# A change to a kernel

A Trainium2 kernel in Tile. Each change is traced through the code before it is run; then its result is given, and at the end why.

## The reference

~~~python
import jax, jax.numpy as jnp
from jax import lax
import numpy as np
D_MODEL = 1024
BATCH = 1
SEQ = 1024
DEPTH = 1
ATT_HEAD_DIM = 64
ATT_HEADS = (D_MODEL // 2) // ATT_HEAD_DIM
ATT_W = ATT_HEADS * ATT_HEAD_DIM
IDX_HEADS = 4
IDX_DIM = 64
TOPK_MAX = 256
Q_BLOCK = 128
HG_KDIM = 128
HG_VDIM = 128
HG_HEADS = (D_MODEL // 2) // HG_VDIM
HG_W = HG_HEADS * HG_VDIM
HG_CHUNK = 64
MIX_W = ATT_W + HG_W
D_FF = 4 * D_MODEL
ROPE_THETA = 10000.0
ALPHA = (2.0 * DEPTH) ** 0.25
BETA = (8.0 * DEPTH) ** -0.25
LN_EPS = 1e-5
RMS_EPS = 1e-6
SPLIT_SIZES = (ATT_W, ATT_W, ATT_W,
               IDX_HEADS * IDX_DIM, IDX_DIM, IDX_HEADS,
               HG_HEADS * HG_KDIM, HG_HEADS * HG_KDIM,
               HG_W, HG_W)
N_IN_COLS = sum(SPLIT_SIZES)
kernel_name = "hymba_dsa_hgrn2_deepnorm"
def _split_points():
    pts, acc = [], 0
    for s in SPLIT_SIZES[:-1]:
        acc += s
        pts.append(acc)
    return pts
def layer_norm(x, g, b):
    xf = x.astype(jnp.float32)
    mu = jnp.mean(xf, axis=-1, keepdims=True)
    var = jnp.mean(jnp.square(xf - mu), axis=-1, keepdims=True)
    y = (xf - mu) * lax.rsqrt(var + LN_EPS) * g.astype(jnp.float32) + b.astype(jnp.float32)
    return y.astype(x.dtype)
def rope(x, pos):
    half = x.shape[-1] // 2
    inv = jnp.power(ROPE_THETA, -jnp.arange(half, dtype=jnp.float32) / half)
    ang = pos[:, None] * inv[None, :]
    cos = jnp.cos(ang)[None, :, None, :]
    sin = jnp.sin(ang)[None, :, None, :]
    xf = x.astype(jnp.float32)
    x1, x2 = xf[..., :half], xf[..., half:]
    return jnp.concatenate([x1 * cos - x2 * sin, x2 * cos + x1 * sin], axis=-1).astype(x.dtype)
def dsa_attention(q, k, v, iq, ik, iw):
    B, S, H, D = q.shape
    topk = min(TOPK_MAX, S // 4)
    n_blocks = S // Q_BLOCK
    kpos = jnp.arange(S, dtype=jnp.int32)
    bidx = jnp.arange(B, dtype=jnp.int32)[:, None, None]
    scale = D ** -0.5
    def block(i):
        start = i * Q_BLOCK
        qb = lax.dynamic_slice_in_dim(q, start, Q_BLOCK, axis=1)
        iqb = lax.dynamic_slice_in_dim(iq, start, Q_BLOCK, axis=1)
        iwb = lax.dynamic_slice_in_dim(iw, start, Q_BLOCK, axis=1)
        qpos = start + jnp.arange(Q_BLOCK, dtype=jnp.int32)
        logits = jnp.einsum('bqhd,bsd->bqhs', iqb, ik).astype(jnp.float32)
        score = jnp.einsum('bqh,bqhs->bqs', iwb.astype(jnp.float32), jax.nn.relu(logits))
        causal = kpos[None, :] <= qpos[:, None]
        score = jnp.where(causal[None], score, -jnp.inf)
        _, idx = lax.top_k(score, topk)
        valid = idx <= qpos[None, :, None]
        ks = k[bidx, idx]
        vs = v[bidx, idx]
        s = jnp.einsum('bqhd,bqkhd->bhqk', qb, ks).astype(jnp.float32) * scale
        s = jnp.where(valid[:, None], s, -jnp.inf)
        p = jax.nn.softmax(s, axis=-1).astype(v.dtype)
        return jnp.einsum('bhqk,bqkhd->bqhd', p, vs)
    out = lax.map(block, jnp.arange(n_blocks, dtype=jnp.int32))
    return out.transpose(1, 0, 2, 3, 4).reshape(B, S, H * D)
def hgrn2(q, f_logit, inp, gate, lb, norm_g):
    B, S, Hh, K = q.shape
    V = inp.shape[-1]
    C = HG_CHUNK
    N = S // C
    f = lb[None, None] + (1.0 - lb[None, None]) * jax.nn.sigmoid(f_logit.astype(jnp.float32))
    logf = jnp.log(f)
    kk = 1.0 - f
    def chunks(a):
        return a.reshape(B, N, C, Hh, a.shape[-1]).transpose(1, 0, 3, 2, 4)
    qc, kc, vc, lc = chunks(q.astype(jnp.float32)), chunks(kk), chunks(inp.astype(jnp.float32)), chunks(logf)
    tri = jnp.arange(C)[:, None] >= jnp.arange(C)[None, :]
    def step(state, xs):
        qh, kh, vh, lh = xs
        b = jnp.cumsum(lh, axis=-2)
        o_inter = jnp.einsum('bhck,bhkv->bhcv', qh * jnp.exp(b), state)
        diff = b[:, :, :, None, :] - b[:, :, None, :, :]
        decay = jnp.exp(jnp.where(tri[None, None, :, :, None], diff, -jnp.inf))
        a = jnp.einsum('bhtk,bhtsk,bhsk->bhts', qh, decay, kh)
        o = o_inter + jnp.einsum('bhts,bhsv->bhtv', a, vh)
        b_last = b[:, :, -1:, :]
        new_state = jnp.exp(b_last[:, :, 0, :])[..., None] * state + \
            jnp.einsum('bhsk,bhsv->bhkv', kh * jnp.exp(b_last - b), vh)
        return new_state, o
    s0 = jnp.zeros((B, Hh, K, V), jnp.float32)
    _, o = lax.scan(step, s0, (qc, kc, vc, lc))
    o = o.transpose(1, 0, 3, 2, 4).reshape(B, S, Hh, V)
    o = o * lax.rsqrt(jnp.mean(jnp.square(o), axis=-1, keepdims=True) + RMS_EPS) * norm_g.astype(jnp.float32)
    o = o * jax.nn.silu(gate.astype(jnp.float32))
    return o.reshape(B, S, Hh * V).astype(inp.dtype)
def setup_inputs(seed: int = 0) -> dict:
    key = jax.random.key(seed)
    ks = jax.random.split(key, 12)
    f32 = jnp.float32
    x = jax.random.normal(ks[0], (BATCH, SEQ, D_MODEL), f32)
    w_in = jax.random.normal(ks[1], (DEPTH, D_MODEL, N_IN_COLS), f32) * D_MODEL ** -0.5
    w_o = jax.random.normal(ks[2], (DEPTH, MIX_W, D_MODEL), f32) * (MIX_W ** -0.5 * BETA)
    lb_logits = jax.random.normal(ks[3], (DEPTH + 1, HG_HEADS, HG_KDIM), f32) * 0.5
    hg_norm_g = 1.0 + 0.02 * jax.random.normal(ks[4], (DEPTH, HG_HEADS, HG_VDIM), f32)
    ln1_g = 1.0 + 0.02 * jax.random.normal(ks[5], (DEPTH, D_MODEL), f32)
    ln1_b = 0.02 * jax.random.normal(ks[6], (DEPTH, D_MODEL), f32)
    w_up = jax.random.normal(ks[7], (DEPTH, D_MODEL, D_FF), f32) * D_MODEL ** -0.5
    w_down = jax.random.normal(ks[8], (DEPTH, D_FF, D_MODEL), f32) * (D_FF ** -0.5 * BETA)
    ln2_g = 1.0 + 0.02 * jax.random.normal(ks[9], (DEPTH, D_MODEL), f32)
    ln2_b = 0.02 * jax.random.normal(ks[10], (DEPTH, D_MODEL), f32)
    return {"x": x, "w_in": w_in, "w_o": w_o, "lb_logits": lb_logits, "hg_norm_g": hg_norm_g,
            "ln1_g": ln1_g, "ln1_b": ln1_b, "w_up": w_up, "w_down": w_down,
            "ln2_g": ln2_g, "ln2_b": ln2_b}
def reference(x, w_in, w_o, lb_logits, hg_norm_g, ln1_g, ln1_b, w_up, w_down, ln2_g, ln2_b):
    B, S, _ = x.shape
    pos = jnp.arange(S, dtype=jnp.float32)
    lower_bounds = jnp.cumsum(jax.nn.softmax(lb_logits.astype(jnp.float32), axis=0), axis=0)
    idx_w_scale = (IDX_HEADS ** -0.5) * (IDX_DIM ** -0.5)
    for l in range(DEPTH):
        proj = x @ w_in[l]
        q, k, v, iq, ik, iw, hq, hf, hi, hg = jnp.split(proj, _split_points(), axis=-1)
        q = rope(q.reshape(B, S, ATT_HEADS, ATT_HEAD_DIM), pos)
        k = rope(k.reshape(B, S, ATT_HEADS, ATT_HEAD_DIM), pos)
        v = v.reshape(B, S, ATT_HEADS, ATT_HEAD_DIM)
        iq = rope(iq.reshape(B, S, IDX_HEADS, IDX_DIM), pos)
        ik = rope(ik.reshape(B, S, 1, IDX_DIM), pos)[:, :, 0, :]
        att = dsa_attention(q, k, v, iq, ik, iw * idx_w_scale)
        hgo = hgrn2(hq.reshape(B, S, HG_HEADS, HG_KDIM),
                    hf.reshape(B, S, HG_HEADS, HG_KDIM),
                    hi.reshape(B, S, HG_HEADS, HG_VDIM),
                    hg.reshape(B, S, HG_HEADS, HG_VDIM),
                    lower_bounds[l], hg_norm_g[l])
        mix = jnp.concatenate([att, hgo], axis=-1) @ w_o[l]
        x = layer_norm(ALPHA * x + mix, ln1_g[l], ln1_b[l])
        h = jnp.square(jax.nn.relu(x @ w_up[l])) @ w_down[l]
        x = layer_norm(ALPHA * x + h, ln2_g[l], ln2_b[l])
    return x
_drawn_inputs = setup_inputs
def setup_inputs(seed=0):
    import zlib
    import numpy as np
    out = dict(_drawn_inputs(seed))
    spreads = {}
    factors = {}
    for name, (base, spread) in spreads.items():
        noise = np.random.default_rng([zlib.crc32(name.encode()), seed]).standard_normal(out[name].shape)
        drawn = base * np.exp(spread * noise) if base else spread * noise
        out[name] = __import__('jax').numpy.asarray(drawn.astype(out[name].dtype))
    for name, factor in factors.items():
        out[name] = (out[name] * factor).astype(out[name].dtype)
    return out
~~~

## The kernel

This version passes the check below.

~~~python
from contextlib import ExitStack
import concourse.bass as bass
import concourse.tile as tile
from concourse import mybir
from concourse._compat import with_exitstack
F32 = mybir.dt.float32
F32R = mybir.dt.float32r
I32 = mybir.dt.int32
U8 = mybir.dt.uint8
I8 = mybir.dt.int8
F16 = mybir.dt.float16
AF = mybir.ActivationFunctionType
OP = mybir.AluOpType
AX = mybir.AxisListType
PSUM = bass.MemoryType.PSUM
DRAM = bass.MemoryType.DRAM
S = 1024
DM = 1024
P = 128
NT = S // P
NK = DM // P
H = 8
HD = 64
IH = 4
GH = 4
DFF = 4096
TOPK = 256
ALPHA = 2.0 ** 0.25
LN_EPS = 1e-5
RMS_EPS = 1e-6
NEG = -1.0e30
OUTCAST = -1.0e38
HUGE = 3.0e38
CQ, CK, CV, CI, CHQ, CHF, CHI, CHG = 0, 512, 1024, 1536, 1860, 2372, 2884, 3396
NI = 324
TC = {"schedule_with_timeline_sim": True}
@with_exitstack
def layer(ctx, tc, x, w_in, w_o, lb_logits, hg_norm_g, ln1_g, ln1_b, w_up, w_down, ln2_g, ln2_b,
          rope_tab, turn_tab, ident_c, causal_c, level_c, block_c, out, probe=None):
    nc = tc.nc
    PE, ACT, DVE, POOL = nc.tensor, nc.scalar, nc.vector, nc.gpsimd
    def dma(dst, src):
        return nc.sync.dma_start(dst, src)
    def rows(ap, c0, c1, k0, nk):
        return ap[k0 * P:(k0 + nk) * P, c0:c1].rearrange("(a p) n -> p a n", p=P)
    def spread(ap, n):
        return bass.AP(tensor=ap.tensor, offset=ap.offset, ap=[[0, P], [1, n]])
    w_in, w_o, w_up, w_down, x = w_in[0], w_o[0], w_up[0], w_down[0], x[0]
    out = out[0]
    base = ctx.enter_context(tc.tile_pool(name="base", bufs=1))
    psum = ctx.enter_context(tc.tile_pool(name="psum", bufs=1, space=PSUM))
    dram = ctx.enter_context(tc.tile_pool(name="dram", bufs=1, space=DRAM))
    def bank(tag, bufs, shape=(P, 512), name="ps"):
        return psum.tile(list(shape), F32, name=name, tag=tag, bufs=bufs)
    def mm_bank(shape=(P, 512)):
        return bank("mm", 4, shape)
    def tr_bank(shape=(P, 4, P)):
        return bank("tr", 2, shape)
    def ou_bank(shape=(P, 512)):
        return bank("ou", 2, shape)
    ident = base.tile([P, P], F32, name="ident")
    dma(ident, ident_c)
    def xt_tile():
        return base.tile([P, 4, NK, P], F32R, name="xt", tag="xt", bufs=4)
    def split_out(hi, lo, src, eng=None):
        first = ACT.activation(hi, src, AF.Copy)
        (eng or DVE).tensor_tensor(lo, src, hi.bitcast(F32), op=OP.subtract)
        return first
    lo_count = [0]
    def weight(srcs, shape, pool_every=2, after=None, halves=False):
        raw = base.tile([P] + shape, F32, name="wraw", tag="wraw", bufs=3)
        off = 0
        for s in srcs:
            n = s.shape[-1]
            if len(shape) == 2:
                dma(raw[:, :, off:off + n], s)
            else:
                dma(raw[:, off:off + n], s)
            off += n
        w = base.tile([P, 2] + shape, F32R, name="w", tag="w", bufs=5)
        lo_count[0] += 1
        eng = POOL if pool_every and lo_count[0] % pool_every == 0 else DVE
        if halves:
            for a in range(shape[0]):
                hi, lo = [w[:, i, a].rearrange("p (x h d) -> p x h d", x=2, d=32) for i in range(2)]
                split_out(hi, lo, raw[:, a].rearrange("p (h x d) -> p x h d", x=2, d=32), eng)
            return w
        hi = split_out(w[:, 0], w[:, 1], raw, eng)
        if after is not None:
            tc.add_manual_dep(hi.ins, after.ins.name, mybir.DependencyInfo(
                mybir.DependencyClass.Sync, mybir.DependencyReason.DATA), reason="room for the attention")
        return w
    def mm3(ps, ah, al, bh, bl, first, last):
        PE.matmul(ps, ah, bh, start=first, stop=False)
        PE.matmul(ps, ah, bl, start=False, stop=False)
        PE.matmul(ps, al, bh, start=False, stop=last)
    XH = [xt_tile(), xt_tile()]
    XL = [xt_tile(), xt_tile()]
    es_x = ctx.enter_context(ExitStack())
    xp = es_x.enter_context(tc.tile_pool(name="xp", bufs=1, reuse_waits="tile"))
    for t in range(NT):
        xn = xp.tile([P, DM], F32, name="xn", bufs=8)
        dma(xn, x[t * P:(t + 1) * P, :])
        for g in range(2):
            ps = tr_bank()
            for i in range(4):
                PE.transpose(ps[:, i], xn[:, (4 * g + i) * P:(4 * g + i + 1) * P], ident)
            split_out(XH[t // 4][:, t % 4, 4 * g:4 * g + 4, :], XL[t // 4][:, t % 4, 4 * g:4 * g + 4, :], ps)
    es_x.close()
    es_s = ctx.enter_context(ExitStack())
    s_pool = es_s.enter_context(tc.tile_pool(name="s_pool", bufs=1, reuse_waits="tile"))
    score = [s_pool.tile([P, P * (3 + j)], F32, name=f"score{j}") for j in range(6)]
    causal = s_pool.tile([P, 2 * P], F32, name="causal")
    es_t = ctx.enter_context(ExitStack())
    tk = es_t.enter_context(tc.tile_pool(name="tk", bufs=1, reuse_waits="tile"))
    es_a0 = ctx.enter_context(ExitStack())
    a0 = es_a0.enter_context(tc.tile_pool(name="a0", bufs=1, reuse_waits="tile"))
    cs = a0.tile([P, NT, 3, 32], F32, name="cs")
    es_k = ctx.enter_context(ExitStack())
    kq = es_k.enter_context(tc.tile_pool(name="kq", bufs=1, reuse_waits="tile", side="right"))
    def natural(segs, evac):
        n = sum(b - a for a, b in segs)
        ws = [weight([rows(w_in, a, b, 2 * kp, 2) for a, b in segs], [2, n], 1) for kp in range(4)]
        for pr in range(4):
            ps = [mm_bank((P, n)) for _ in range(2)]
            for k in range(NK):
                w = ws[k // 2]
                for i in range(2):
                    t = 2 * pr + i
                    mm3(ps[i], XH[t // 4][:, t % 4, k, :], XL[t // 4][:, t % 4, k, :],
                        w[:, 0, k % 2, :], w[:, 1, k % 2, :], k == 0, k == NK - 1)
            for i in range(2):
                evac(2 * pr + i, ps[i])
            yield
    def turned(c0, dst):
        ws = [weight([rows(w_in, c0, c0 + 512, 2 * kp, 2)], [2, 512], 1, halves=True) for kp in range(4)]
        for g in range(2):
            for i in range(2):
                ps = [mm_bank() for _ in range(2)]
                for k in range(NK):
                    w = ws[k // 2]
                    for b in range(2):
                        sl = slice((2 * b + g) * P, (2 * b + g + 1) * P)
                        mm3(ps[b].rearrange("p (t n) -> p t n", t=4), w[:, 0, k % 2, sl], w[:, 1, k % 2, sl],
                            XH[i][:, :, k, :], XL[i][:, :, k, :], k == 0, k == NK - 1)
                n = slice(i * 512, (i + 1) * 512)
                for b in range(2):
                    u = kq.tile([P, 512], F32, name="ru", bufs=2)
                    v = kq.tile([P, 512], F32, name="rv", bufs=2)
                    DVE.tensor_tensor(u, ps[b], tab[:, 0, n], op=OP.mult)
                    DVE.tensor_tensor(v, ps[1 - b], tab[:, 1, n], op=OP.mult)
                    POOL.tensor_tensor(u, u, v, op=OP.add if b else OP.subtract)
                    parts = kq.tile([P, 2, 512], F32R, name="rparts", bufs=2)
                    split_out(parts[:, 0], parts[:, 1], u)
                    for j in range(2):
                        dma(dst[j, 4 * g:4 * g + 4, b, :, n], parts[:, j].bitcast(F32))
                yield
    def transposed(segs, evac):
        ws = [weight([rows(w_in, a, b, 2 * kp, 2) for a, b in segs], [2, 512], 1) for kp in range(4)]
        for c in range(4):
            ps = [mm_bank() for _ in range(2)]
            for k in range(NK):
                w = ws[k // 2]
                sl = slice(c * P, (c + 1) * P)
                for i in range(2):
                    mm3(ps[i].rearrange("p (t n) -> p t n", t=4), w[:, 0, k % 2, sl], w[:, 1, k % 2, sl],
                        XH[i][:, :, k, :], XL[i][:, :, k, :], k == 0, k == NK - 1)
            for i in range(2):
                evac(c, i, ps[i])
            yield
    def rope(pool, ps, t, nh):
        pv = ps.rearrange("p (h b d) -> p h b d", h=nh, b=2)
        t1 = pool.tile([P, nh, 2, 32], F32, name="rope1", tag="rope1", bufs=2)
        t2 = pool.tile([P, nh, 2, 32], F32, name="rope2", tag="rope2", bufs=1)
        DVE.tensor_tensor(t1, pv, cs[:, t, 0:1, :].unsqueeze(1).to_broadcast([P, nh, 2, 32]), op=OP.mult)
        for b in range(2):
            DVE.tensor_tensor(t2[:, :, b, :], pv[:, :, 1 - b, :],
                              cs[:, t, 1 + b:2 + b, :].to_broadcast([P, nh, 32]), op=OP.mult)
        POOL.tensor_tensor(t1, t1, t2, op=OP.add)
        return t1.rearrange("p h b d -> p h (b d)")
    iqs = []
    ikh = ikl = iw = None
    def idx_evac(t, ps):
        nonlocal ikh, ikl, iw
        r = rope(a0, ps[:, :320], t, 5)
        if t == 0:
            iqs.extend(a0.tile([P, 768], F32R, name=f"iqs{h}") for h in range(IH))
            ikh = a0.tile([P, S], F32R, name="ikh")
            ikl = a0.tile([P, S], F32R, name="ikl")
            iw = a0.tile([P, NT, IH], F32, name="iw")
        rr = a0.tile([P, 5, 2, HD], F32, name="ir", bufs=2)
        for i in range(2):
            POOL.tensor_copy(rr[:, :, i], r)
        rr = rr.rearrange("p h i d -> p h (i d)")
        ACT.activation(iw[:, t, :], ps[:, 320:324], AF.Copy, scale=0.0625)
        sl = slice(t * P, (t + 1) * P)
        tp = tr_bank((P, P))
        PE.transpose(tp, rr[:, 4], ident)
        split_out(ikh[:, sl], ikl[:, sl], tp)
        if t >= 2:
            sq = slice((t - 2) * P, (t - 1) * P)
            tp = tr_bank()
            for h in range(IH):
                PE.transpose(tp[:, h], rr[:, h], ident)
            for h in range(IH):
                ACT.activation(iqs[h][:, sq], tp[:, h], AF.Copy)
                DVE.tensor_tensor(iqs[h][64:, sq], tp[64:, h], iqs[h][64:, sq].bitcast(F32), op=OP.subtract)
    dma(cs, rope_tab)
    for _ in natural([(CI, CI + NI)], idx_evac):
        pass
    tab = kq.tile([P, 2, S], F32, name="tab")
    dma(tab, turn_tab)
    dma(causal, causal_c)
    level = tk.tile([P, 5, 32], U8, name="level")
    levelf = tk.tile([P, 5, 32], F32, name="levelf")
    dma(levelf, level_c)
    DVE.tensor_copy(level, levelf)
    block = tk.tile([P, 32], F32, name="block")
    dma(block, block_c)
    normg = tk.tile([P, 512], F32, name="normg")
    dma(normg, spread(hg_norm_g, 512))
    def logits():
        for j in range(6):
            t = j + 2
            W = P * (t + 1)
            for h in range(IH):
                for c0 in range(0, W, 512):
                    n = min(512, W - c0)
                    ps = ou_bank()
                    PE.matmul(ps[:, :n], iqs[h][:, j * P:(j + 1) * P], ikh[:, c0:c0 + n], start=True, stop=False)
                    PE.matmul(ps[:, :n], iqs[h][:, j * P:(j + 1) * P], ikl[:, c0:c0 + n], start=False, stop=True)
                    sl = slice(c0, c0 + n)
                    r = a0.tile([P, 512], F32, name="relu", bufs=2)
                    ACT.activation(r[:, :n], ps[:, :n], AF.Relu)
                    if h == 0:
                        DVE.tensor_scalar(score[j][:, sl], r[:, :n], iw[:, t, h:h + 1], None, op0=OP.mult)
                    else:
                        DVE.scalar_tensor_tensor(score[j][:, sl], r[:, :n], iw[:, t, h:h + 1], score[j][:, sl],
                                                 op0=OP.mult, op1=OP.add)
                yield
            POOL.affine_select(score[j][:, t * P:], score[j][:, t * P:], pattern=[[-1, P]], compare_op=OP.is_ge,
                               fill=OUTCAST, base=0, channel_multiplier=1)
    qd = dram.tile([2, H, 2, 32, S], F32, name="qd")
    kd = dram.tile([2, H, 2, 32, S], F32, name="kd")
    vd = dram.tile([S, 512], F32, name="vd")
    NB = 3
    junk = tk.tile([P, S], U8, name="junk")
    equal = tk.tile([P, S], F16, name="equal")
    pos = tk.tile([P, S], F16, name="pos")
    thr = tk.tile([P, 6], F32, name="thr")
    rest = tk.tile([P, 6], F32, name="rest")
    wide = [P * (3 + j) for j in range(6)]
    def reach(j, at, op, res):
        DVE.tensor_scalar(junk[:, :wide[j]], score[j], at, 0.0, op0=op, op1=OP.add, accum_out=res)
    def topk_counts():
        cnt = tk.tile([P, NB], F32, name="cnt")
        cand = tk.tile([P, NB], I32, name="cand")
        acc = tk.tile([P, NB], I32, name="acc")
        cur = thr[:, :NB].bitcast(I32)
        for j in range(NB):
            reach(j, 0.0, OP.is_ge, cnt[:, j:j + 1])
        DVE.tensor_scalar(cur, cnt, float(TOPK), -1.0, op0=OP.is_lt, op1=OP.mult)
        yield
        for b in range(30, -1, -1):
            DVE.tensor_scalar(cand, cur, 1 << b, None, op0=OP.bitwise_xor)
            for j in range(NB):
                reach(j, cand[:, j:j + 1].bitcast(F32), OP.is_ge, cnt[:, j:j + 1])
            DVE.tensor_scalar(acc, cnt, float(TOPK), None, op0=OP.is_ge)
            DVE.copy_predicated(cur, acc, cand)
            yield
    def topk_signs():
        n = 6 - NB
        sjunk = tk.tile([P, S], I8, name="sjunk")
        cnt = tk.tile([P, n], F32, name="scnt")
        cand = tk.tile([P, n], I32, name="scand")
        cur = tk.tile([P, n], I32, name="scur")
        acc = tk.tile([P, n], I32, name="sacc")
        need = tk.tile([P, n], F32, name="need")
        for j in range(n):
            DVE.memset(need[:, j:j + 1], float(2 * TOPK - wide[NB + j]))
        def signs(bias):
            for j in range(n):
                ACT.activation(sjunk[:, :wide[NB + j]], score[NB + j], AF.Sign,
                               bias=0.0 if bias is None else bias[:, j:j + 1], scale=1.0,
                               accum_out=cnt[:, j:j + 1])
        signs(None)
        DVE.tensor_tensor(cnt, cnt, need, op=OP.is_lt)
        DVE.tensor_scalar(cur, cnt, -1.0, None, op0=OP.mult)
        DVE.tensor_scalar(cur, cur, -(1 << 31), None, op0=OP.bitwise_xor)
        yield
        for b in range(30, -1, -1):
            DVE.tensor_scalar(cand, cur, 1 << b, None, op0=OP.bitwise_xor)
            signs(cand.bitcast(F32))
            DVE.tensor_tensor(acc, cnt, need, op=OP.is_ge)
            DVE.copy_predicated(cur, acc, cand)
            yield
        t = thr[:, NB:]
        DVE.tensor_scalar(t.bitcast(I32), cur, -(1 << 31), None, op0=OP.bitwise_xor)
        least = tk.tile([P, n], F32, name="least")
        for j in range(n):
            w = wide[NB + j]
            reach(NB + j, t[:, j:j + 1], OP.is_gt, cnt[:, j:j + 1])
            for c in range(0, w, 512):
                hide = tk.tile([P, 512], F32, name="hide")[:, :min(512, w - c)]
                sc = score[NB + j][:, c:min(w, c + 512)]
                DVE.tensor_scalar(hide, sc, t[:, j:j + 1], HUGE, op0=OP.is_le, op1=OP.mult)
                DVE.tensor_tensor_reduce(hide, hide, sc, 1.0, least[:, j:j + 1] if c else HUGE, op0=OP.add,
                                         op1=OP.min, accum_out=least[:, j:j + 1])
            yield
        DVE.tensor_scalar(acc, cnt, float(TOPK), None, op0=OP.is_ge)
        DVE.copy_predicated(t, acc, least)
        yield
    def select(js):
        for j in js:
            w = wide[j]
            reach(j, thr[:, j:j + 1], OP.is_gt, rest[:, j:j + 1])
            DVE.tensor_scalar(rest[:, j:j + 1], rest[:, j:j + 1], -1.0, float(TOPK), op0=OP.mult, op1=OP.add)
            DVE.tensor_scalar(equal[:, :w], score[j], thr[:, j:j + 1], None, op0=OP.is_equal)
            DVE.tensor_tensor_scan(pos[:, :w], equal[:, :w], equal[:, :w], 0.0, op0=OP.add, op1=OP.max)
            DVE.scalar_tensor_tensor(equal[:, :w], pos[:, :w], rest[:, j:j + 1], equal[:, :w], op0=OP.is_le,
                                     op1=OP.mult)
            DVE.scalar_tensor_tensor(score[j], score[j], thr[:, j:j + 1], equal[:, :w], op0=OP.is_gt, op1=OP.add)
            DVE.tensor_scalar(score[j], score[j], -1.0, -NEG, op0=OP.add, op1=OP.mult)
            yield
    def topk_a():
        yield from topk_counts()
        yield from select(range(NB))
    def topk_b():
        yield from topk_signs()
        yield from select(range(NB, 6))
    lbs = tk.tile([P, 2, GH], F32, name="lbs")
    oml = tk.tile([P, GH], F32, name="oml")
    def lower_bound():
        raw = tk.tile([8, P], F32, name="lbraw")
        dma(raw, lb_logits.rearrange("r h k -> (r h) k"))
        ps = tr_bank((P, 8))
        PE.transpose(ps, raw, ident[:8, :8])
        e = tk.tile([P, 2, GH], F32, name="lbe")
        m = tk.tile([P, GH], F32, name="lbm")
        ACT.activation(e.rearrange("p r h -> p (r h)"), ps, AF.Copy)
        DVE.tensor_tensor(m, e[:, 0], e[:, 1], op=OP.max)
        DVE.tensor_tensor(e, e, m.unsqueeze(1).to_broadcast([P, 2, GH]), op=OP.subtract)
        ACT.activation(e, e, AF.Exp)
        DVE.tensor_tensor(m, e[:, 0], e[:, 1], op=OP.add)
        DVE.reciprocal(m, m)
        DVE.tensor_tensor(lbs[:, 0], e[:, 0], m, op=OP.mult)
        DVE.tensor_scalar(oml, lbs[:, 0], -1.0, 1.0, op0=OP.mult, op1=OP.add)
    def hi_evac(t, ps):
        ACT.activation(HI[:, t, :], ps, AF.Copy)
    hgp = {}
    def hgrn_evac(pair):
        def evac(c, half, ps):
            h = 2 * pair + c % 2
            if c < 2:
                q = a1.tile([P, 4, P], F32, name="hgq", bufs=6)
                ACT.activation(q.rearrange("p c n -> p (c n)"), ps, AF.Copy)
                hgp[h, half, "q"] = q
            else:
                f = a1.tile([P, 512], F32, name="hgf", bufs=4)
                ACT.activation(f, ps, AF.Sigmoid)
                POOL.tensor_scalar(f, f, oml[:, h:h + 1], lbs[:, 0, h:h + 1], op0=OP.mult, op1=OP.add)
                hgp[h, half, "f"] = f
        return evac
    state = {}
    def rms_scale(ss, n, eps):
        POOL.tensor_scalar(ss, ss, 1.0 / n, eps, op0=OP.mult, op1=OP.add)
        POOL.tensor_tensor(ss, ss, mhalf[:, :1].to_broadcast(list(ss.shape)), op=OP.pow)
    mhalf = base.tile([P, 1], F32, name="mhalf")
    POOL.memset(mhalf, -0.5)
    def hgrn_unit(h, half):
        q, f = hgp.pop((h, half, "q")), hgp.pop((h, half, "f"))
        kk = a1.tile([P, 4, P], F32, name="hgk", bufs=2)
        kf = kk.rearrange("p c n -> p (c n)")
        qf = q.rearrange("p c n -> p (c n)")
        tot = a1.tile([P, 512], F32, name="hgt", bufs=2)
        A = hgA[h % 2]
        D = a1.tile([P, 4, 32], F32, name="hgD", bufs=2)
        POOL.tensor_scalar(kf, f, -1.0, 1.0, op0=OP.mult, op1=OP.add)
        hs = slice(h * P, (h + 1) * P)
        T, off = [f], 0
        for li in range(7):
            n = 256 >> li
            t2 = T[-1].rearrange("p (b two) -> p b two", two=2)
            T.append(tot[:, off:off + n])
            POOL.tensor_tensor(T[-1], t2[:, :, 0], t2[:, :, 1], op=OP.mult)
            off += n
        def blocks(m, n, at, by):
            lv = ou_bank((P, 4, n))
            for c in range(4):
                for i in at:
                    PE.matmul(lv[i:i + m, c], kk[:, c, i:i + m], q[:, c, i + by:i + by + n], start=True, stop=True)
            return lv
        lv = blocks(32, 32, range(0, P, 32), 0)
        DVE.tensor_tensor(qf, qf, f, op=OP.mult)
        DVE.tensor_tensor(D, lv, block.unsqueeze(1).to_broadcast([P, 4, 32]), op=OP.mult)
        yield
        for li in range(7):
            m = 1 << li
            nb = 256 // m
            if li < 5:
                lv = blocks(32, 32, range(0, P, 32), 0)
            else:
                lv = blocks(m, m, range(0, P, 2 * m), m)
            t2 = T[li].rearrange("p (b two) -> p b two", two=2)
            qv = qf.rearrange("p (b two m) -> p b two m", two=2, m=m)
            kv = kf.rearrange("p (b two m) -> p b two m", two=2, m=m)
            DVE.tensor_tensor(qv[:, :, 1, :], qv[:, :, 1, :], t2[:, :, 0:1].to_broadcast([P, nb, m]), op=OP.mult)
            DVE.tensor_tensor(kv[:, :, 0, :], kv[:, :, 0, :], t2[:, :, 1:2].to_broadcast([P, nb, m]), op=OP.mult)
            if li < 5:
                DVE.copy_predicated(D, level[:, li:li + 1, :].to_broadcast([P, 4, 32]), lv)
            if li == 4:
                for i in range(0, P, 32):
                    POOL.tensor_copy(A[i:i + 32, :, i:i + 32], D[i:i + 32])
            if li > 4:
                for i in range(0, P, 2 * m):
                    ACT.activation(A[i:i + m, :, i + m:i + 2 * m], lv[i:i + m], AF.Copy)
            yield
        T = T[-1]
        tp = tr_bank()
        for c in range(4):
            PE.transpose(tp[:, c], kk[:, c], ident)
        kt = a1.tile([P, 4, P], F32, name="hgkt", bufs=1)
        ACT.activation(kt, tp, AF.Copy)
        U = ou_bank((P, 4, P))
        nu = 4 if half == 0 else 3
        for c in range(nu):
            PE.matmul(U[:, c], kt[:, c], HI[:, 4 * half + c, hs], start=True, stop=True)
        st = []
        for c in range(4):
            st.append(state.get(h))
            if c < nu:
                s = a1.tile([P, P], F32, name="hgst", bufs=9)
                if state.get(h) is None:
                    DVE.tensor_copy(s, U[:, c])
                else:
                    DVE.scalar_tensor_tensor(s, state[h], T[:, c:c + 1], U[:, c], op0=OP.mult, op1=OP.add)
                state[h] = s
        yield
        o = ou_bank((P, 4, P))
        for c in range(4):
            PE.matmul(o[:, c], A[:, c], HI[:, 4 * half + c, hs], start=True, stop=st[c] is None)
            if st[c] is not None:
                PE.matmul(o[:, c], q[:, c], st[c], start=False, stop=True)
        ss = a1.tile([P, 4], F32, name="hgss", bufs=2)
        for c in range(4):
            sq = a1.tile([P, P], F32, name="hgsq", bufs=2)
            ACT.activation(sq, o[:, c], AF.Square, accum_out=ss[:, c:c + 1])
        rms_scale(ss, P, RMS_EPS)
        for c in range(4):
            DVE.scalar_tensor_tensor(HI[:, 4 * half + c, hs], o[:, c], ss[:, c:c + 1], normg[:, hs],
                                     op0=OP.mult, op1=OP.mult)
        yield
    def hgrn(pair):
        for half in range(2):
            for _ in zip(hgrn_unit(2 * pair, half), hgrn_unit(2 * pair + 1, half)):
                yield
    def v_evac(t, ps):
        r = a1.tile([P, 512], F32, name="vr", tag="rope1", bufs=2)
        ACT.activation(r, ps, AF.Copy)
        dma(vd[t * P:(t + 1) * P, :], r)
    def gate_evac(t, ps):
        g = a1.tile([P, 512], F32, name="gate", tag="rope1", bufs=2)
        ACT.activation(g, ps, AF.Sigmoid)
        DVE.tensor_tensor(g, g, ps, op=OP.mult)
        POOL.tensor_tensor(HI[:, t, :], HI[:, t, :], g, op=OP.mult)
    lower_bound()
    groups = {1: lambda: turned(CK, kd), 5: lambda: turned(CQ, qd),
              9: lambda: natural([(CHI, CHI + 512)], hi_evac),
              13: lambda: transposed([(CHQ, CHQ + 256), (CHF, CHF + 256)], hgrn_evac(0)),
              17: lambda: transposed([(CHQ + 256, CHQ + 512), (CHF + 256, CHF + 512)], hgrn_evac(1)),
              21: lambda: natural([(CV, CV + 512)], v_evac),
              25: lambda: natural([(CHG, CHG + 512)], gate_evac)}
    side = [(logits(), 0, 2, 25), (topk_a(), 2, 20, 35), (topk_b(), 2, 20, 39), (hgrn(0), 16, 21, 20), (hgrn(1), 20, 26, 20)]
    for at in range(1, 29):
        if at in groups:
            g = groups[at]()
        if at == 9:
            es_k.close()
            es_a0.close()
            es_h = ctx.enter_context(ExitStack())
            h_pool = es_h.enter_context(tc.tile_pool(name="h_pool", bufs=1, reuse_waits="tile", side="right"))
            HI = h_pool.tile([P, NT, 512], F32, name="HI")
            es_a1 = ctx.enter_context(ExitStack())
            a1 = es_a1.enter_context(tc.tile_pool(name="a1", bufs=1, reuse_waits="tile"))
            hgA = [a1.tile([P, 4, P], F32, name=f"hgA{i}") for i in range(2)]
            for i in range(2):
                POOL.memset(hgA[i], 0.0)
        next(g, None)
        for gen, a, b, n in side:
            if a < at <= b:
                for _ in range(n * (at - a) // (b - a) - n * (at - a - 1) // (b - a)):
                    next(gen, None)
                if at == b:
                    for _ in gen:
                        pass
        if probe and "score" in probe and at == 2:
            for j in range(6):
                dma(probe["score"][j * P:(j + 1) * P, :P * (3 + j)], score[j])
    if probe and "hgo" in probe:
        for t in range(NT):
            dma(probe["hgo"][t * P:(t + 1) * P, :], HI[:, t, :])
    if probe and "bias" in probe:
        for j in range(6):
            dma(probe["bias"][j * P:(j + 1) * P, :P * (3 + j)], score[j])
    es_a1.close()
    es_t.close()
    MH = [xt_tile(), xt_tile()]
    ML = [xt_tile(), xt_tile()]
    def turn_hg():
        for t in range(NT):
            ps = tr_bank()
            for i in range(4):
                PE.transpose(ps[:, i], HI[:, t, i * P:(i + 1) * P], ident)
            split_out(MH[t // 4][:, t % 4, 4:, :], ML[t // 4][:, t % 4, 4:, :], ps)
            yield
    es_b = ctx.enter_context(ExitStack())
    bp = es_b.enter_context(tc.tile_pool(name="bp", bufs=1, reuse_waits="tile"))
    scale = HD ** -0.5
    pairs, probs, parts = {}, {}, {}
    def fetch(hp):
        qs = bp.tile([P, 2, S], F32R, name="qs", bufs=2)
        for j in range(2):
            dma(qs[j * HD:(j + 1) * HD].bitcast(F32), qd[j, 2 * hp:2 * hp + 2].rearrange("h x d s -> (x d) h s"))
        ks = []
        for hh in range(2):
            ks.append(base.tile([P, 2, S], F32R, name="ks", tag="w", bufs=5))
            for r in range(2):
                dma(ks[hh][r * HD:(r + 1) * HD].bitcast(F32), kd[:, 2 * hp + hh].rearrange("j x d s -> (x d) j s"))
        va = base.tile([P, NT, P], F32, name="va", tag="wraw", bufs=3)
        dma(va, vd[:, hp * P:(hp + 1) * P].rearrange("(t p) n -> p t n", p=P))
        pairs[hp] = {"ks": ks, "qs": qs, "va": va}
    def scores(hp, t):
        ks, qs = pairs[hp]["ks"], pairs[hp]["qs"]
        W = P * (t + 1)
        mask = causal[:, P:] if t == 0 else causal if t == 1 else score[t - 2]
        cuts = 1 if W <= 512 else 2
        n = W // cuts
        mx = bp.tile([P, 2, 2], F32, name="mx", bufs=4)
        sums = bp.tile([P, 2], F32, name="sums", bufs=4)
        nm = bp.tile([P, 2], F32, name="nm", bufs=4)
        pr = [bp.tile([P, S], F32, name="pr", bufs=6) for _ in range(2)]
        for hh in range(2):
            for ci in range(cuts):
                c = slice(ci * n, (ci + 1) * n)
                ps = mm_bank()
                PE.matmul(ps[:, :n], qs[:, hh, t * P:(t + 1) * P], ks[hh][:, 0, c], start=True, stop=False)
                PE.matmul(ps[:, :n], qs[:, hh, t * P:(t + 1) * P], ks[hh][:, 1, c], start=False, stop=True)
                DVE.tensor_tensor_reduce(pr[hh][:, c], ps[:, :n], mask[:, c], 1.0, mx[:, 0, hh:hh + 1] if ci else -HUGE,
                                         op0=OP.add, op1=OP.max, accum_out=mx[:, ci, hh:hh + 1])
        POOL.tensor_scalar(nm, mx[:, cuts - 1], -scale, None, op0=OP.mult)
        for hh in range(2):
            pairs[hp]["last"] = ACT.activation(pr[hh][:, :W], pr[hh][:, :W], AF.Exp, bias=nm[:, hh:hh + 1],
                                               scale=scale, accum_out=sums[:, hh:hh + 1])
        DVE.reciprocal(sums, sums)
        for hh in range(2):
            POOL.tensor_scalar(pr[hh][:, :W], pr[hh][:, :W], sums[:, hh:hh + 1], None, op0=OP.mult)
        probs[hp, t] = pr
    evacs = [0]
    def turn(hp, t):
        parts[hp, t] = []
        for pr in probs.pop((hp, t)):
            pt = bp.tile([P, NT, P], F32, name="pt", bufs=4)
            for g in range(0, t + 1, 4):
                n = min(4, t + 1 - g)
                tp = tr_bank()
                for i in range(n):
                    PE.transpose(tp[:, i], pr[:, (g + i) * P:(g + i + 1) * P], ident)
                evacs[0] += 1
                if evacs[0] % 2:
                    ACT.activation(pt[:, g:g + n], tp[:, :n], AF.Copy)
                else:
                    DVE.tensor_copy(pt[:, g:g + n], tp[:, :n])
            parts[hp, t].append(pt)
    def gather(hp, t):
        half, i = divmod(t, 4)
        if i == 0:
            pairs[hp]["o"] = ou_bank((P, 4, P))
        o, va, pt = pairs[hp]["o"], pairs[hp]["va"], parts.pop((hp, t))
        for g in range(t + 1):
            for hh in range(2):
                sl = slice(hh * HD, (hh + 1) * HD)
                PE.matmul(o[sl, i], va[:, g, sl], pt[hh][:, g], start=g == 0, stop=g == t)
        if i == 3:
            split_out(MH[half][:, :, hp, :], ML[half][:, :, hp, :], o)
    steps = [(hp, t) for hp in range(H // 2) for t in range(NT)]
    hgt = turn_hg()
    fetch(0)
    for _ in range(4):
        next(hgt)
    for n in range(len(steps) + 3):
        if n < len(steps):
            scores(*steps[n])
            if steps[n][1] == 2 and steps[n][0] < 3:
                fetch(steps[n][0] + 1)
            if n < 4:
                next(hgt, None)
        if 0 <= n - 2 < len(steps):
            turn(*steps[n - 2])
        if 0 <= n - 3:
            gather(*steps[n - 3])
    last = pairs[3]["last"]
    es_b.close()
    es_h.close()
    es_s.close()
    fp = ctx.enter_context(tc.tile_pool(name="fp", bufs=1, reuse_waits="tile"))
    ACC = fp.tile([P, NT, DM], F32, name="ACC")
    def ln_consts(g, b):
        gt = fp.tile([P, DM], F32, name="lng")
        bt = fp.tile([P, DM], F32, name="lnb")
        dma(gt, spread(g, DM))
        dma(bt, spread(b, DM))
        return gt, bt
    def layer_norm(t, gb):
        st = fp.tile([P, 2, 6], F32, name="bst", bufs=2)
        mv = fp.tile([P, 2], F32, name="bmv", bufs=2)
        for i in range(2):
            DVE.bn_stats(st[:, i], ACC[:, t, i * 512:(i + 1) * 512])
        DVE.bn_aggr(mv, st)
        rms_scale(mv[:, 1:2], 1, LN_EPS)
        DVE.scalar_tensor_tensor(ACC[:, t], ACC[:, t], mv[:, 0:1], gb[0], op0=OP.subtract, op1=OP.mult)
        DVE.scalar_tensor_tensor(ACC[:, t], ACC[:, t], mv[:, 1:2], gb[1], op0=OP.mult, op1=OP.add)
    ln1 = ln_consts(ln1_g, ln1_b)
    NH, NL = [None] * 2, [None] * 2
    for half in range(2):
        cs_ = slice(half * 512, half * 512 + 512)
        ws = [weight([rows(w_o, half * 512, half * 512 + 512, 2 * kp, 2)], [2, 512], after=last) for kp in range(4)]
        for prt in range(4):
            ps = [mm_bank() for _ in range(2)]
            for k in range(NK):
                for i in range(2):
                    t = 2 * prt + i
                    mm3(ps[i], MH[t // 4][:, t % 4, k, :], ML[t // 4][:, t % 4, k, :],
                        ws[k // 2][:, 0, k % 2, :], ws[k // 2][:, 1, k % 2, :], k == 0, k == NK - 1)
            for i in range(2):
                t = 2 * prt + i
                xr = fp.tile([P, 512], F32, name="xr", bufs=3)
                dma(xr, x[t * P:(t + 1) * P, cs_])
                DVE.scalar_tensor_tensor(ACC[:, t, cs_], xr, ALPHA, ps[i], op0=OP.mult, op1=OP.add)
                if half == 1:
                    layer_norm(t, ln1)
    def turn_x1(half):
        NH[half], NL[half] = xt_tile(), xt_tile()
        for t in range(4):
            for g in range(2):
                ps = tr_bank()
                for i in range(4):
                    PE.transpose(ps[:, i], ACC[:, 4 * half + t, (4 * g + i) * P:(4 * g + i + 1) * P], ident)
                split_out(NH[half][:, t, 4 * g:4 * g + 4, :], NL[half][:, t, 4 * g:4 * g + 4, :], ps)
    if probe and "x1" in probe:
        for t in range(NT):
            dma(probe["x1"][t * P:(t + 1) * P, :], ACC[:, t])
    ln2 = ln_consts(ln2_g, ln2_b)
    ND = DFF // P
    CH = 2
    NC = ND // CH
    wus, wds, hs_ = {}, {}, {}
    def up_weights(c):
        wus[c] = [weight([w_up[:, (c * CH + d) * P:(c * CH + d + 1) * P].rearrange("(a p) n -> p a n", p=P)],
                         [NK, P]) for d in range(CH)]
    def down_weights(c):
        wds[c] = [weight([w_down[(c * CH + d) * P:(c * CH + d + 1) * P, :]], [DM]) for d in range(CH)]
    def up(c, half):
        for d in range(CH):
            ps = ou_bank()
            for k in range(NK):
                mm3(ps.rearrange("p (t n) -> p t n", t=4), wus[c][d][:, 0, k], wus[c][d][:, 1, k],
                    NH[half][:, :, k, :], NL[half][:, :, k, :], k == 0, k == NK - 1)
            r = fp.tile([P, 512], F32, name="r", bufs=2)
            ACT.activation(r, ps, AF.Relu)
            h2 = fp.tile([P, 512], F32, name="h2", bufs=2)
            POOL.tensor_tensor(h2, r, r, op=OP.mult)
            ht = fp.tile([P, 2, 512], F32R, name="ht", bufs=8)
            split_out(ht[:, 0], ht[:, 1], h2)
            hs_[c, half, d] = ht
    def down(cs):
        for t in range(NT):
            for g in range(2):
                gs = slice(g * 512, (g + 1) * 512)
                ts = slice((t % 4) * P, (t % 4 + 1) * P)
                ps = mm_bank()
                cd = [(c, d) for c in cs for d in range(CH)]
                for c, d in cd:
                    ht = hs_[c, t // 4, d]
                    mm3(ps, ht[:, 0, ts], ht[:, 1, ts], wds[c][d][:, 0, gs], wds[c][d][:, 1, gs],
                        (c, d) == cd[0], (c, d) == cd[-1])
                if cs[0] == 0:
                    DVE.scalar_tensor_tensor(ACC[:, t, gs], ACC[:, t, gs], ALPHA, ps, op0=OP.mult, op1=OP.add)
                else:
                    DVE.tensor_tensor(ACC[:, t, gs], ACC[:, t, gs], ps, op=OP.add)
            if cs[-1] == NC - 1:
                layer_norm(t, ln2)
                dma(out[t * P:(t + 1) * P, :], ACC[:, t])
    for c in range(NC):
        up_weights(c)
        down_weights(c)
        for half in range(2):
            if c == 0:
                turn_x1(half)
            up(c, half)
        if c == NC - 1:
            down([c - 1, c])
        elif c < NC - 2:
            down([c])
_INS = ["x", "w_in", "w_o", "lb_logits", "hg_norm_g", "ln1_g", "ln1_b", "w_up", "w_down", "ln2_g", "ln2_b"]
def _tables():
    import numpy as np
    half = HD // 2
    inv = np.power(np.float32(10000.0), -np.arange(half, dtype=np.float32) / np.float32(half)).astype(np.float32)
    ang = (np.arange(S, dtype=np.float32)[:, None] * inv[None, :]).astype(np.float32)
    cos, sin = np.cos(ang).astype(np.float32), np.sin(ang).astype(np.float32)
    tab = np.stack([cos, -sin, sin], 1).reshape(NT, P, 3, half).transpose(1, 0, 2, 3)
    causal = np.zeros((P, 2 * P), np.float32)
    causal[:, P:] = np.where(np.arange(P)[None, :] <= np.arange(P)[:, None], 0.0, NEG)
    level = np.zeros((P, 5, 32), np.float32)
    s, t = np.arange(P)[:, None] % 32, np.arange(32)[None, :]
    for i in range(5):
        m = 1 << i
        level[:, i] = (s // (2 * m) == t // (2 * m)) & ((s // m) % 2 == 0) & ((t // m) % 2 == 1)
    turn = np.stack([np.tile(cos.T, (4, 1)), np.tile(sin.T, (4, 1))], 1)
    return {"rope_tab": np.ascontiguousarray(tab), "turn_tab": turn, "ident_c": np.eye(P, dtype=np.float32),
            "causal_c": causal, "level_c": level,
            "block_c": (s == t).astype(np.float32)}
def kernel(**inputs):
    import numpy as np
    import concourse.bacc as bacc
    from concourse.bass_utils import run_bass_kernel_spmd
    nc = bacc.Bacc("TRN2", target_bir_lowering=False, num_devices=1)
    arrays, args = {}, []
    for name, a in [(n, inputs[n]) for n in _INS] + list(_tables().items()):
        a = np.ascontiguousarray(a)
        arrays[f"in_{name}_dram"] = a
        args.append(nc.dram_tensor(f"in_{name}_dram", a.shape, mybir.dt.from_np(a.dtype), kind="ExternalInput").ap())
    out = nc.dram_tensor("out_0_dram", (1, S, DM), F32, kind="ExternalOutput").ap()
    with tile.TileContext(nc, **TC) as tc:
        layer(tc, *args, out)
    r = run_bass_kernel_spmd(nc, [arrays], core_ids=[0])
    return r.results[0]["out_0_dram"]
~~~

## The check

Each version is built for the chip and then run in the instruction-level simulator with its race detector on. The run must end, and the outputs must be finite and agree with the reference within bounds. A version can fail by a data race, a semaphore race, a deadlock, NaN or inf, wrong values, a read of memory that it has not written, or a refusal by the build. The simulator fills memory that was never written with NaN and refuses most reads of bytes that still belong to an earlier tile. Tile gives a tile its slot at its first write; tiles of one tag take their slots in the order in which the code first writes them, while other ready work may be reordered; a deadlock over slots is found when the kernel is built.

## Change 1, to the kernel above

~~~diff
--- before.py
+++ after.py
@@ -350,8 +350,8 @@
     hgp = {}
     def hgrn_evac(pair):
         def evac(c, half, ps):
-            h = 2 * pair + c % 2
-            if c < 2:
+            h = 2 * pair + c // 2
+            if c % 2 == 0:
                 q = a1.tile([P, 4, P], F32, name="hgq", bufs=6)
                 ACT.activation(q.rearrange("p c n -> p (c n)"), ps, AF.Copy)
                 hgp[h, half, "q"] = q
@@ -373,7 +373,7 @@
         kf = kk.rearrange("p c n -> p (c n)")
         qf = q.rearrange("p c n -> p (c n)")
         tot = a1.tile([P, 512], F32, name="hgt", bufs=2)
-        A = hgA[h % 2]
+        A = hgA[half]
         D = a1.tile([P, 4, 32], F32, name="hgD", bufs=2)
         POOL.tensor_scalar(kf, f, -1.0, 1.0, op0=OP.mult, op1=OP.add)
         hs = slice(h * P, (h + 1) * P)
@@ -450,10 +450,9 @@
             DVE.scalar_tensor_tensor(HI[:, 4 * half + c, hs], o[:, c], ss[:, c:c + 1], normg[:, hs],
                                      op0=OP.mult, op1=OP.mult)
         yield
-    def hgrn(pair):
-        for half in range(2):
-            for _ in zip(hgrn_unit(2 * pair, half), hgrn_unit(2 * pair + 1, half)):
-                yield
+    def hgrn(h):
+        for _ in zip(hgrn_unit(h, 0), hgrn_unit(h, 1)):
+            yield
     def v_evac(t, ps):
         r = a1.tile([P, 512], F32, name="vr", tag="rope1", bufs=2)
         ACT.activation(r, ps, AF.Copy)
@@ -464,13 +463,16 @@
         DVE.tensor_tensor(g, g, ps, op=OP.mult)
         POOL.tensor_tensor(HI[:, t, :], HI[:, t, :], g, op=OP.mult)
     lower_bound()
+    def hgrn_cols(pair):
+        return [(c + h * P, c + (h + 1) * P) for h in (2 * pair, 2 * pair + 1) for c in (CHQ, CHF)]
     groups = {1: lambda: turned(CK, kd), 5: lambda: turned(CQ, qd),
               9: lambda: natural([(CHI, CHI + 512)], hi_evac),
-              13: lambda: transposed([(CHQ, CHQ + 256), (CHF, CHF + 256)], hgrn_evac(0)),
-              17: lambda: transposed([(CHQ + 256, CHQ + 512), (CHF + 256, CHF + 512)], hgrn_evac(1)),
+              13: lambda: transposed(hgrn_cols(0), hgrn_evac(0)),
+              17: lambda: transposed(hgrn_cols(1), hgrn_evac(1)),
               21: lambda: natural([(CV, CV + 512)], v_evac),
               25: lambda: natural([(CHG, CHG + 512)], gate_evac)}
-    side = [(logits(), 0, 2, 25), (topk_a(), 2, 20, 35), (topk_b(), 2, 20, 39), (hgrn(0), 16, 21, 20), (hgrn(1), 20, 26, 20)]
+    side = [(logits(), 0, 2, 25), (topk_a(), 2, 16, 36), (topk_b(), 2, 16, 36), (hgrn(0), 14, 17, 10), (hgrn(1), 17, 20, 10),
+            (hgrn(2), 20, 23, 10), (hgrn(3), 23, 26, 10)]
     for at in range(1, 29):
         if at in groups:
             g = groups[at]()
@@ -535,8 +537,10 @@
         mask = causal[:, P:] if t == 0 else causal if t == 1 else score[t - 2]
         cuts = 1 if W <= 512 else 2
         n = W // cuts
+        if t == 0:
+            pairs[hp]["sums"] = bp.tile([P, NT, 2], F32, name="sums", bufs=2)
+        sums = pairs[hp]["sums"][:, t]
         mx = bp.tile([P, 2, 2], F32, name="mx", bufs=4)
-        sums = bp.tile([P, 2], F32, name="sums", bufs=4)
         nm = bp.tile([P, 2], F32, name="nm", bufs=4)
         pr = [bp.tile([P, S], F32, name="pr", bufs=6) for _ in range(2)]
         for hh in range(2):
@@ -551,9 +555,6 @@
         for hh in range(2):
             pairs[hp]["last"] = ACT.activation(pr[hh][:, :W], pr[hh][:, :W], AF.Exp, bias=nm[:, hh:hh + 1],
                                                scale=scale, accum_out=sums[:, hh:hh + 1])
-        DVE.reciprocal(sums, sums)
-        for hh in range(2):
-            POOL.tensor_scalar(pr[hh][:, :W], pr[hh][:, :W], sums[:, hh:hh + 1], None, op0=OP.mult)
         probs[hp, t] = pr
     evacs = [0]
     def turn(hp, t):
@@ -581,7 +582,17 @@
                 sl = slice(hh * HD, (hh + 1) * HD)
                 PE.matmul(o[sl, i], va[:, g, sl], pt[hh][:, g], start=g == 0, stop=g == t)
         if i == 3:
-            split_out(MH[half][:, :, hp, :], ML[half][:, :, hp, :], o)
+            sums = pairs[hp]["sums"][:, 4 * half:4 * half + 4]
+            wide = bq.tile([P, 4, 2, HD], F32, name="wide", bufs=2)
+            DVE.reciprocal(sums, sums)
+            POOL.tensor_copy(wide, sums.unsqueeze(3).to_broadcast([P, 4, 2, HD]))
+            ps = tr_bank()
+            for i in range(4):
+                PE.matmul(ps[:, i], wide[:, i].rearrange("p h d -> p (h d)"), ident, start=True, stop=True)
+            r = bq.tile([P, 4, P], F32, name="recip", bufs=2)
+            ACT.activation(r, ps, AF.Copy)
+            DVE.tensor_tensor(r, o, r, op=OP.mult)
+            split_out(MH[half][:, :, hp, :], ML[half][:, :, hp, :], r, POOL)
     steps = [(hp, t) for hp in range(H // 2) for t in range(NT)]
     hgt = turn_hg()
     fetch(0)
@@ -594,13 +605,15 @@
                 fetch(steps[n][0] + 1)
             if n < 4:
                 next(hgt, None)
+            if n == 4:
+                es_h.close()
+                bq = es_b.enter_context(tc.tile_pool(name="bq", bufs=1, reuse_waits="tile", side="right"))
         if 0 <= n - 2 < len(steps):
             turn(*steps[n - 2])
         if 0 <= n - 3:
             gather(*steps[n - 3])
     last = pairs[3]["last"]
     es_b.close()
-    es_h.close()
     es_s.close()
     fp = ctx.enter_context(tc.tile_pool(name="fp", bufs=1, reuse_waits="tile"))
     ACC = fp.tile([P, NT, DM], F32, name="ACC")
~~~

### Trace

1. The diff, hunk by hunk.
 - `hgrn_evac`: head becomes `2 * pair + c // 2`, and even c goes to tag hgq, odd c to hgf.
 - `A = hgA[half]`: scratch is chosen by half, not head parity.
 - `hgrn(h)`: one head, both halves zipped.
 - `hgrn_cols` gives four 128-column segments to `transposed`.
 - `side`: new windows, topk ends at 16, heads end at 17, 20, 23 and 26.
 - `scores`: `sums` becomes one [P, 8, 2] tile per head pair (bufs 2), and the reciprocal and POOL normalisation are dropped.
 - `gather`: a reciprocal, a broadcast, four matmuls into a tr bank, an ACT copy, a DVE product and a POOL split.
 - `es_h.close()` moves to n == 4, where pool bq opens on the right.

2. Columns. `hgrn_cols(0)` iterates h outer, c inner: (CHQ, h0), (CHF, h0), (CHQ, h1), (CHF, h1). `weight` lays them at offsets 0, 128, 256 and 384. So c=0 is q of h0, c=1 f of h0, c=2 q of h1, c=3 f of h1. This matches `c // 2` and `c % 2`. Pair 1 gives heads 2 and 3. Four DMAs per raw tile fill all 512 columns.

3. Are q and f ready when a unit pops them? `hgrn(0)` has window (14, 17], so its first step is at=15. q of h0 is evacuated at 13 and f at 14. `hgrn(1)` starts at 18, with f of h1 from 16. `hgrn(2)` starts at 21, f from 18. `hgrn(3)` starts at 24, f from 20. Every pop finds its key.

4. Can the slots deadlock? hgq has 6. Writes are two at 13, two at 15, two at 17, and the seventh and eighth at 19. Those reuse the slots of h0, whose last reader `PE.matmul(o[:, c], q[:, c], st[c]...)` is emitted by at=17. hgf has 4: two at 14, two at 16, then two at 18 reuse h0's, last read at step 2 of the unit (level 0). hgk, hgt and hgD have 2 each, one per half, and the earlier head is drained before the next starts. hgst has 9, and one head needs 4 + 3 = 7. The next head's tiles reuse slots whose readers came earlier. No cycle here.

5. State order inside the zip. At step 9, unit (h,0) makes states 0 to 3 and leaves `state[h]` at the fourth. Unit (h,1) runs next in the same step and reads it as `st[0]`. Unit (h,0) holds its own `st` list with None for c=0. The recurrence order is right.

6. `hgA[half]`: the blocks written are the same positions for every head, and blocks below them keep the memset zero. Head h+1 overwrites after head h's matmuls, a dependency Tile tracks. The two units of one zip use different tiles.

7. HI has three roles: `hi_evac` fills it with the input values at 9 to 12, the unit reads it and then replaces it with normalised output, and `gate_evac` multiplies it in place over all 512 columns. Does each unit finish its tiles before the gate reaches them? The gate group starts at 25: `natural` does tiles 2pr and 2pr+1 per step, so at=25 gates t=0,1, at=26 t=2,3, at=27 t=4,5, at=28 t=6,7. In the loop, `next(g, None)` comes before the side generators.

8. A unit's yields: one after D, seven for the levels, one after U, one after o, ten in all. HI is read in step 9 (`PE.matmul(U[:, c], kt[:, c], HI[...])`) and in step 10 (`PE.matmul(o[:, c], A[:, c], HI[...])`), and written in step 10. For `(hgrn(3), 23, 26, 10)`: at=24 gives 10*1//3 = 3 steps, at=25 gives 6 - 3 = 3, at=26 gives 10 - 6 = 4. Steps 7 to 10 are therefore emitted at at=26, after that trip's `next(g)`.

9. Consequence for head 3, half 0, tiles 0 to 3. At 25 and 26 `POOL.tensor_tensor(HI[:, t, :], HI[:, t, :], g, op=OP.mult)` multiplies columns 384:512 while they still hold the raw input. Then at 26 the unit reads inp·silu(gate) as its values and writes the normalised result, which is never gated afterwards. Half 1 of head 3 writes tiles 4 to 7 at 26, before the gates of 27 and 28, but its starting state was built from gated inputs.

10. Was the earlier timetable safe from this? The old `(hgrn(1), 20, 26, 20)` gave cumulative steps 3, 6, 10, 13, 16, 20 at 21 to 26. Half 0 ended with step 10 at at=23, before 25, and half 1 ended at 26, before the gate of t=4 at 27. So the passing order depended on half 0 going first, which the new zip removes. Tile orders accesses by the order traced, so it enforces the wrong order faithfully: no race, only other values. `hgrn(2)` drains at 23 and heads 0 and 1 earlier, so only head 3 is hit.

11. Size of the error. The reference multiplies o by silu(gate) after the rms norm. Here 512 rows of 128 channels lack a factor that varies in sign and size per element, and their inputs are altered by it. Those channels are one eighth of the mix and go through `w_o` into every output column. The norm brings them to about unit size, so the error is comparable to the channel itself, not a rounding.

12. Top-k windows: `topk_a` has 32 + 3 yields and `topk_b` 39; both are drained at 16 and need only scores complete at 2. They do not touch HI.

13. Attention hunk. `sums` is made at t == 0 in `pairs[hp]`, which `fetch` created at t == 2 of the previous pair. Each exp writes its own [P,1] column before `gather` reads four tiles' worth at i == 3, three steps later. The matmul gives out[(h d), query] = wide[query, (h d)], the layout of o. `DVE.tensor_tensor(r, o, r)` has one PSUM input; POOL's operands (`wide`, `sums`, `r`, the parts) are all in SBUF, which respects the Trainium skill's PSUM page on GpSimd. Local `wide` does not disturb the outer list. Normalising after the product is the same mathematics.

14. Pools. `turn_hg` gets four nexts beforehand and four at n=0..3, so all eight HI tiles are read before `es_h.close()` at n=4. bq takes 2×2 KiB for wide and 2×2 KiB for recip, 8 KiB where HI had 16 KiB. First use is at n=6. Closing `es_b` closes bq and bp before `es_s`.

15. Weighing: slots, shapes, layout and pools close. The fault in steps 7 to 9 is certain on every schedule, since dependencies follow the traced order. The values stay finite: sigmoid products are bounded and the rms has its eps. The forecast is a run that ends cleanly with outputs off, through head 3 of the gated recurrence.

Verdict before the run: it gives wrong values (chance of passing: 3 in 100).

### Result

The version gave wrong values.

~~~text
output 0 (1, 1024, 1024): relative error 1.137e-01 (under 2e-2 is asked for); farthest at (0, 415, 334): -0.6317403316497803 for 0.31596824526786804
~~~

## Trying a fix

Steps 7 to 9 found this fault: the relative error 1.137e-01 and row 415, in half 0, fit head 3 gated too early. A repair must finish hgrn(3) by at=24; shortening the last two windows does so and keeps the new pairing.

~~~diff
--- before.py
+++ after.py
@@ -473,5 +473,5 @@
               25: lambda: natural([(CHG, CHG + 512)], gate_evac)}
     side = [(logits(), 0, 2, 25), (topk_a(), 2, 16, 36), (topk_b(), 2, 16, 36), (hgrn(0), 14, 17, 10), (hgrn(1), 17, 20, 10),
-            (hgrn(2), 20, 23, 10), (hgrn(3), 23, 26, 10)]
+            (hgrn(2), 20, 22, 10), (hgrn(3), 22, 24, 10)]
     for at in range(1, 29):
         if at in groups:
~~~

`hgrn(2)` runs at 21 and 22 and `hgrn(3)` at 23 and 24, five steps each trip, so every read and write of HI by a head precedes the first gate at 25. The q and f tiles of head 3 exist from 19 and 20. No tile or slot count changes, and each head still drains before the next. What remains is a value fault in the attention hunk that the first one hid; its layout and arithmetic look right. Chance of passing: 95 in 100.

The patched version passed the check.

The pass confirms that draining head 3 at 24, before the first gate at 25, restores the values; the version was not run on a chip, and no run tested the attention hunk alone. The patch cures the fault. It moves the last step of head 2 from trip 23 to trip 22 and that of head 3 from trip 26 to trip 24. "must finish hgrn(3) by at=24" holds only while the gate group starts at 25 and the two halves end together: starting the group at 27, with a longer loop, would also do, and so would ending half 0 by 24 and half 1 by 26.

## Why change 1 failed

Each unit must write `HI` before `gate_evac` multiplies its tiles in place. The rule comes from the code: dependent accesses to one buffer keep the order in which the generators issue them, and `next(g, None)` precedes the side generators. In the first passing kernel the halves ran one after the other, half 0 of heads 2 and 3 ending at 23. A chip would compute the same wrong product.

The trace in hindsight. Steps 7 to 9 decided it, and their counts hold: ten yields, then 3, 3 and 4 steps. The patched version keeps the column, `hgA[half]`, `sums` and pool changes of steps 2, 5, 6, 13 and 14 together with the windows of `hgrn(0)`, `hgrn(1)` and both top-k generators, so in the simulator those doubts of steps 3, 4 and 12 are settled as well. Only the windows of `hgrn(2)` and `hgrn(3)` moved, so the pass does not test their failing form; the failing run itself reached its outputs, with no missing key and no deadlock. No second fault showed, so the value fault that the try named as remaining in the attention hunk did not appear.

To carry over. When interleaved generators are re-paired or given new windows, work out at which trip each yield lands and compare it with in-place updates of the same buffer by the main loop.
